# A change to a kernel

A Trainium2 kernel in raw Bass. Each change is traced through the code before it is run; then its result is given, and at the end why.

## The inputs

From the reference program:

~~~python
D_MODEL = 1024
BATCH = 1
SEQ = 512
DEPTH = 1
DEC_BATCH = 8
DEC_SEQ = 1
PAST_LEN = 4096
PAGE_SIZE = 128
N_META = 16
MIX_WIDTH = D_MODEL
SSM_WIDTH = MIX_WIDTH // 2
CONV_WIDTH = MIX_WIDTH - SSM_WIDTH
SSM_GROUP_CH = 16
SSM_GROUPS = SSM_WIDTH // SSM_GROUP_CH
SSM_STATE = 64
CONV_HEADS = 8
CONV_HEAD_DIM = CONV_WIDTH // CONV_HEADS
CONV_K = 3
N_EXPERTS = 32
TOP_K = 4
D_FF = D_MODEL
SWIGLU_LIMIT = 7.0
SWIGLU_ALPHA = 1.702
MOE_BLOCK = 128
EPS = 1e-5
DT_MIN = 1e-3
DT_MAX = 1e-1
kernel_name = "hymba_s5_shortconv_moe_step"
~~~

The reference program's inputs, by name, type and shape:

~~~text
x_prompt: float32 [1, 512, 1024]
x_sample: float32 [8, 1, 1024]
state_ssm_re: float32 [1, 8, 32, 64]
state_ssm_im: float32 [1, 8, 32, 64]
state_conv: float32 [1, 8, 2, 512]
meta_tokens: float32 [16, 1024]
norm_mix: float32 [1, 1024]
w_in: float32 [1, 1024, 2048]
ssm_a_re: float32 [1, 32, 64]
ssm_a_im: float32 [1, 32, 64]
ssm_log_dt: float32 [1, 32]
ssm_b_re: float32 [1, 32, 64, 16]
ssm_b_im: float32 [1, 32, 64, 16]
ssm_c_re: float32 [1, 32, 16, 64]
ssm_c_im: float32 [1, 32, 16, 64]
ssm_d: float32 [1, 512]
w_glu: float32 [1, 512, 512]
b_glu: float32 [1, 512]
conv_w: float32 [1, 3, 512]
norm_out_ssm: float32 [1, 512]
norm_out_conv: float32 [1, 512]
w_out: float32 [1, 1024, 1024]
norm_ffn: float32 [1, 1024]
w_router: float32 [1, 1024, 32]
b_router: float32 [1, 32]
w_gate_up: float32 [1, 32, 1024, 2048]
b_gate_up: float32 [1, 32, 2048]
w_down: float32 [1, 32, 1024, 1024]
b_down: float32 [1, 32, 1024]
norm_final: float32 [1024]
~~~

## The kernel

This version passes the check below. Parts that the changes do not touch are left out, as marked.

~~~python
import math
from contextlib import ExitStack
import concourse.bass as bass
from concourse import mybir
F32 = mybir.dt.float32
F32R = mybir.dt.float32r
BF16 = mybir.dt.bfloat16
I32 = mybir.dt.int32
U32 = mybir.dt.uint32
ALU = mybir.AluOpType
ACT = mybir.ActivationFunctionType
AX_X = mybir.AxisListType.X
P = 128
D = 1024
KD = D // P
NMETA, SEQ, NDEC = 16, 512, 8
NPROMPT = NMETA + SEQ
TOK = NPROMPT + NDEC
# ... lines 19 to 21 left out
MT = W // P
GROUPS, GCH, NS = 32, 16, 64
GP = GROUPS // 2
# ... lines 25 to 29 left out
E = 32
# ... lines 31 to 33 left out
LIMIT = 7.0
ALPHA = 1.702
# ... lines 36 to 52 stand in the diff
NOVER = TOK * TOPK // Q_SLOTS + 1
Q_TILES = TOK // Q_SLOTS + 1
# ... lines 55 to 57 left out
SLOTS = 6
MISS = 4096.0
# ... lines 60 to 71 left out
def hybrid_step(nc, a, out):
    scratch = {
        "u": nc.dram_tensor("u_shuffle", [W, CH, YC], F32).ap(),
        "hf": nc.dram_tensor("ffn_in", [TOK, D], F32).ap(),
        "acc": nc.dram_tensor("token_sums", [TOK, D], F32).ap(),
        "bias": nc.dram_tensor("bias_rows", [E, 4, 3, 512], BF16).ap(),
    }
    with ExitStack() as ctx:
        def sb(stack, name, shape, dt=F32):
            return stack.enter_context(nc.sbuf_tensor(name, shape, dt))
        def sem(name):
            return ctx.enter_context(nc.semaphore(name))
        bank = [ctx.enter_context(nc.psum_tensor(f"bank{i}", [P, 512], F32)) for i in range(8)]
        keep = {
            "x": sb(ctx, "x", [P, NT, D]),
            "ident": sb(ctx, "ident", [P, P]),
            "ones": sb(ctx, "ones_col", [P, 1]),
            "conv_ss": sb(ctx, "conv_ss", [P, NT]),
            "pcol": sb(ctx, "pcol", [P, PC]),
                "ring_lo": sb(ctx, "ring_lo", [P, 16, 1024]),
        }
        with ExitStack() as st:
# ... lines 94 to 100 left out
            with ExitStack() as s2:
# ... lines 102 to 104 left out
                landed = keep["landed"]
                experts(nc, a, out, scratch, s2, sb, sem, bank, keep, mid, tables, landed)
def mixer(nc, a, out, scratch, stack, sb, sem, bank, keep, mid):
    def buf(name, shape, dt=F32):
        return sb(stack, name, shape, dt)
    x, ident = keep["x"], keep["ident"]
# ... lines 111 to 145 left out
    FIRST = ((0, 2), (2, 3), (3, NT))
# ... lines 147 to 172 left out
    NM, CW, NOS, NOC, DS, BG = 0, 8, 20, 24, 28, 32
# ... lines 174 to 180 left out
    x_in = [sem(f"m_x_in{i}") for i in range(NT)]
# ... lines 182 to 632 left out
        def done(ins):
            count[0] += 1
            ins.then_inc(dve_step, 1)
            dve.wait_ge(dve_step, count[0])
# ... lines 637 to 695 left out
        mag, rho, kk, r, hh, h2, sn, vs, t0, t1, cs, er, ei, er2, ei2, nr, den, cr, ci = (sm[:, i, :] for i in range(19))
        are, aim, dre, dim = (par[:, i, :] for i in range(4))
        BIG = 12582912.0
# ... lines 699 to 779 left out
        def wide(v):
            return v.rearrange("p (g t h) -> p g t h", g=GP, t=CH)
# ... lines 782 to 908 left out
def loop_tables(stack, sb):
    return {
        "rank": sb(stack, "rank", [P, NT, E]),
        "slotval": sb(stack, "slotval", [P, NT, E, 2, 3], BF16),
        "iota_s": sb(stack, "iota_s", [P, P]),
        "iota_h": sb(stack, "iota_h", [P, P]),
        "iota_q": sb(stack, "iota_q", [P, P]),
        "one_b": sb(stack, "one_b", [P, 1], BF16),
        "bias": sb(stack, "bias", [P, 512], BF16),
# ... lines 918 to 920 left out
        "spare": sb(stack, "spare", [P, 1]),
        "zero": sb(stack, "zero", [P, 1]),
        "full": sb(stack, "full", [P, 1]),
# ... lines 924 to 933 stand in the diff
        src = a["w_gate_up"][0].rearrange("e (p k) n -> e p k n", p=P)[e, :, 2 * j:2 * j + 2, :]
        dst = keep["ring_lo"][:, 4 * j:4 * j + 4, :].rearrange("p (k u) n -> p k (u n)", k=2)
# ... lines 936 to 940 left out
def bias_load(eng, scratch, tb, e, c):
    return eng.dma_start(tb["bias"][32 * c:32 * c + 3, :], scratch["bias"][e, c])
def bias_load_small(eng, scratch, rows_b, e, c):
    src = scratch["bias"].rearrange("e (f h) r (u n) -> e h u r f n", f=2, u=2)[e, c // 2, c % 2]
    return eng.dma_start(rows_b[32 * c:32 * c + 3, :].rearrange("r (f n) -> r f n", f=2), src)
# ... lines 946 to 949 left out
def router(nc, a, scratch, stack, sb, sem, bank, keep, mid, tb):
    def buf(name, shape, dt=F32):
        return sb(stack, name, shape, dt)
    x, ident = keep["x"], keep["ident"]
    ymix, cmix, w_out = mid["ymix"], mid["cmix"], mid["w_out"]
    xg, onehot = loop_views(mid)[0], loop_views(mid)[1]
    sq = buf("sq", [P, MT, TOK])
    gffn = buf("gffn", [P, D])
    hf = buf("hf", [P, 2, D])
# ... lines 959 to 962 left out
    tri = buf("tri", [P, P], BF16)
    mixv = buf("mixv", [P, 3, 2 * NT])
    row = buf("row", [P, 5, NT])
    lg = buf("lg", [P, NT, E])
    top = buf("top", [P, NT, 8])
# ... lines 968 to 973 stand in the diff
    gate = buf("gate", [P, NT, E])
# ... lines 975 to 982 left out
    tokv = buf("tokv", [P, NT])
# ... lines 984 to 989 stand in the diff
    pos_rank_i = buf("pos_rank_i", [P, NPOS], I32)
    pos_rank = buf("pos_rank", [P, NPOS])
    order_row = buf("order_row", [E, E])
# ... lines 993 to 997 left out
    by_size = buf("by_size", [E, 1])
    at_pos = buf("at_pos", [E, NPOS], BF16)
    cap = buf("cap", [E, 2])
    left_over = buf("left_over", [E, 1])
    tiles_in = buf("tiles_in", [E, Q_TILES])
    extra = buf("extra", [E, 1])
    extra_b = buf("extra_b", [E, 1], BF16)
    before = buf("before", [E, 1])
# ... lines 1006 to 1015 left out
    keep["landed"] = [sem(f"landed{j}") for j in range(LOADS)]
    keep["loop"] = {n: sem("e_" + n) for n in "onehot idx x_in xT_psum x_hi x_lo w_hi w_lo sel_psum bias_used".split()}
    e = keep["loop"]
    keep["rest"] = {"onehot": (s["consts"], 1), "sel_psum": (s["first_psum"], 1), "sel": (s["mix_var"], 1), "row": (s["mix_root"], 1),
                    "idx": (s["wr"], 1), "x_in": (sem("rest_x_in"), 0), "xT": (s["count_psum"], 1), "x_s": (s["xg_clear"], 1),
                    "sums": (s["upto_psum"], 1), "clip": (s["extra"], 1), "sig": (s["tabs"], 1), "h": (s["held"], 1),
                    "hT": (s["rank_psum"], NT), "h_s": (s["exp"], NT), "y_psum": (s["x_var"], NT), "y_sb": (s["x_root"], NT),
                    "stored": (sem("rest_stored"), 0), "used": (s["mask"], NT), "bias": (s["wr_in"], 32)}
# ... lines 1024 to 1027 left out
    bias_in, bias_in0 = keep["spent"]["bias_in"]
    acc_set, acc_set0 = keep["spent"]["acc_set"]
    bdn_in, bdn_in0 = keep["spent"]["bdn_in"]
    keep["bd_added"] = sem("bd_added")
# ... lines 1032 to 1042 stand in the diff
        if q == 0:
            o = 32 * (2 * h + c)
# ... lines 1045 to 1047 left out
    def _(sp):
        sp.dma_start(w_r[:], a["w_router"][0].rearrange("(k p) e -> p k e", p=P)).then_inc(s["wr_in"], 16)
        sp.dma_start(b_r[:], a["b_router"].to_broadcast([P, E])).then_inc(s["wr_in"], 16)
# ... lines 1051 to 1055 left out
        for q, i in enumerate(TILES):
            if q == Q:
                sp.wait_ge(s["mm"], 4 * Q + 3)
                for j in (4, 5):
                    weight_load(sp, a, keep, mid, 0, j).then_inc(keep["landed"][j], 16)
            sp.wait_ge(s["x_new"], 2 * q + 2)
            sp.dma_start(scratch["acc"][i * P:i * P + rows(i), :], x[0:rows(i), i, :]).then_inc(acc_set, 16)
            sp.wait_ge(s["hf"], q + 1)
# ... lines 1064 to 1070 stand in the diff
        sp.wait_ge(e["x_in"], 16)
        for j in range(6, LOADS):
            weight_load(sp, a, keep, mid, 0, j).then_inc(keep["landed"][j], 16)
    @block.gpsimd
    def _(pool):
        g = nc.gpsimd
        steps = [0]
        def done(ins):
            steps[0] += 1
# ... lines 1080 to 1094 stand in the diff
            pool.dma_start(bq[c * E:(c + 1) * E, :], a["b_gate_up"][0][:, c * 512:(c + 1) * 512]).then_inc(s["bias_in"], 16)
        done(g.memset(tb["one_b"][:], 1.0))
        pool.wait_ge(s["bias_in"], 64)
# ... lines 1098 to 1103 left out
        for c in range(4):
            pool.dma_start(scratch["bias"][:, c], bparts[c * E:(c + 1) * E]).then_inc(s["bias_set"], 16)
        pool.wait_ge(s["bias_set"], 16 * 4)
        pool.wait_ge(s["mm"], 4 * NT)
        g.memset(xg, 0.0).then_inc(s["xg_clear"], 1)
        pool.wait_ge(s["xg_clear"], 1)
# ... lines 1110 to 1117 stand in the diff
        def near_rsqrt(out, half, v, signal):
            count[0] += 1
# ... lines 1120 to 1122 left out
        def take_xT(q):
            n = rows(TILES[q])
            act.wait_ge(s["xT_psum"], q + 1)
# ... lines 1126 to 1182 left out
        act.wait_ge(s["hf"], NT)
# ... lines 1184 to 1189 left out
        act.wait_ge(s["gT_psum"], 2)
# ... lines 1191 to 1203 stand in the diff
            i, n = TILES[0], rows(TILES[0])
# ... lines 1205 to 1303 left out
        nc.tensor.transpose(bank[3][:, 0:P], gate4[:, Q].rearrange("p c e -> p (c e)"), ident[:]).then_inc(s["gT_psum"], 1)
# ... lines 1305 to 1313 left out
        for i in range(NT):
            last = nc.tensor.matmul(bank[6][:, 208:214], onehot[:, i, :], tb["slotval"][:, i, 0, :, :].rearrange("p b c -> p (b c)"),
# ... lines 1316 to 1329 stand in the diff
    def _(dve):
        v = nc.vector
        steps = [0]
        def done(ins):
            steps[0] += 1
            ins.then_inc(s["step"], 1)
            dve.wait_ge(s["step"], steps[0])
# ... lines 1337 to 1352 left out
        v.tensor_reduce(fold[:], ident[:].rearrange("p (c e) -> p e c", c=P // E), AX_X, ALU.add)
        dve.wait_ge(s["mix_root"], 1)
        done(newton(mixv[:, 0], mixv[:, 1], mixv[:, 2]))
# ... lines 1356 to 1386 stand in the diff
            dve.wait_ge(s["mm"], 4 * q + 2 * h + 1)
# ... lines 1388 to 1390 left out
        def variance(q):
            i, n = TILES[q], rows(TILES[q])
            dve.wait_ge(s["xsq"], 2 * q + 2)
            v.tensor_scalar(row[0:n, 2, i:i + 1], row[0:n, 0, i:i + 1], row[0:n, 1, i:i + 1], EPS, ALU.add, ALU.add).then_inc(s["x_var"], 1)
# ... lines 1395 to 1406 left out
        def pick_experts(q):
# ... lines 1408 to 1421 left out
                v.tensor_reduce(mask_b[:, i, :], eqk[:], AX_X, ALU.max).then_inc(s["mask"], 1)
# ... lines 1423 to 1429 stand in the diff
            dve.wait_ge(s["mask"], q + 1)
# ... lines 1431 to 1450 left out
        def positions():
# ... lines 1452 to 1454 left out
            done(v.scalar_tensor_tensor(out=key_col[:], in0=bank[6][0:E, 240:241], scalar=float(E), in1=order_col[:], op0=ALU.mult, op1=ALU.add))
            done(v.tensor_scalar(larger[:], key_row[:], key_col[:, 0:1], None, ALU.is_gt))
            done(v.tensor_reduce(by_size[:], larger[:], AX_X, ALU.add))
# ... lines 1458 to 1471 stand in the diff
            v.tensor_copy(tb["pos_i"][:], bank[7][:, 200:200 + NPOS])
            done(v.tensor_copy(before[:], bank[7][0:E, NT * E + 1:NT * E + 2]))
            v.tensor_scalar(begun[:], nth[0:E, 0:NB], before[:, 0:1], None, ALU.is_ge)
            v.tensor_tensor(first_b[:], cap[:, 0:1], before[:], ALU.subtract)
            done(v.tensor_tensor(upto[:], before[:], extra[:], ALU.add))
            v.scalar_tensor_tensor(out=held[:], in0=nth[0:E, 0:NB], scalar=upto[:, 0:1], in1=begun[:], op0=ALU.is_lt, op1=ALU.mult).then_inc(s["held"], 1)
            dve.wait_ge(e["sel_psum"], 1)
            v.tensor_copy(tb["over_i"][:, 0, :], bank[6][:, 256:256 + NB])
# ... lines 1480 to 1494 stand in the diff
        dve.wait_ge(s["wr_in"], 32)
        v.tensor_tensor(w_r[:], w_r[:], keep["pcol"][:, PC_NF:PC_NF + KD].unsqueeze(2).to_broadcast([P, KD, E]), ALU.mult).then_inc(s["wr"], 1)
# ... lines 1497 to 1522 left out
        dve.wait_ge(s["ranked"], NT)
# ... lines 1524 to 1530 stand in the diff
    def buf(name, shape, dt=F32):
# ... lines 1532 to 1543 stand in the diff
    xg, onehot = loop_views(mid)
    yo = yflat[:, D:2 * D]
    g_sb, u_sb, h_sb = (cflat[:, c * 512:(c + 1) * 512] for c in range(3))
    idx_next, zero = tb["idx_next"], tb["zero"]
    sel = buf("sel", [P, 2])
# ... lines 1549 to 1563 left out
    x_in = keep["x_in"]
    t = {n: v[0] for n, v in keep["spent"].items()}
    t0 = {n: v[1] for n, v in keep["spent"].items()}
# ... lines 1567 to 1578 left out
    def raw(j):
        if j < 16:
            k, half = SWEEP[j]
# ... lines 1582 to 1592 stand in the diff
        more = more_blocks(eng) if more is None else more
# ... lines 1594 to 1600 left out
    def expert_at(eng, q):
        return eng.value_load(tb["pos_i"][0:1, bass.ds(q, 1)], min_val=0, max_val=E - 1)
    @block.sync
    def _(sp):
# ... lines 1605 to 1612 left out
        def load_behind_wide(e, q, lq, small=False):
            (bias_rows_small if small else bias_rows)(e, q)
            for j in range(LOADS):
                sp.wait_ge(s["w_lo"], UNITS * lq + (4, 8, 14, 16, 18, 20, 22, 24)[j])
                weight_load(sp, a, keep, mid, e, j).then_inc(landed[j], 16)
        def load_behind_small(e, q, sq, small=False):
            (bias_rows_small if small else bias_rows)(e, q)
            for j in range(LOADS):
                sp.wait_ge(t["s_used"], t0["s_used"] + LOADS * sq + (j + 1))
                weight_load(sp, a, keep, mid, e, j).then_inc(landed[j], 16)
        def load_behind_rest(e, q, lq):
            bias_rows_small(e, q)
            for j in range(LOADS):
                sp.wait_ge(s["w_lo"], UNITS * lq + (4, 8, 14, 16, 18, 20, 22, 24)[j])
                if j % 4 < 3:
                    sp.wait_ge(r["used"], r0["used"] + 3 * (j // 4) + j % 4 + 1)
                else:
# ... lines 1630 to 1637 stand in the diff
            load_behind_wide(expert_at(sp, q + 2), q + 2, i + WIDES[run], not extra)
        with sp.Fori(0, PAIRS[0] - 1) as i:
# ... lines 1640 to 1676 left out
    def _(pool):
        pool.sem_inc(s["y_out"], 1)
        def gather(q, parts=1):
            pool.wait_ge(s["idx"], q + 1)
            pool.sem_inc(t["turns"], 1)
            nc.gpsimd.indirect_dma_start(xg[:, 0:D // parts], None, row_parts["hf", parts],
                                         bass.IndirectOffsetOnAxis(ap=idx_next[:, 0:1].bitcast(U32), axis=0),
                                         bounds_check=parts * TOK - 1, oob_is_err=False).then_inc(s["x_in"], 16)
        def scatter(q, side, parts=1):
            pool.wait_ge(s["y_sb"], q + 1)
            pool.sem_inc(t["turns"], 1)
            nc.gpsimd.indirect_dma_start(row_parts["acc", parts], bass.IndirectOffsetOnAxis(ap=row_cur[:, side:side + 1].bitcast(U32), axis=0),
                                         yo[:, 0:D // parts], None, bounds_check=parts * TOK - 1, oob_is_err=False,
                                         compute_op=ALU.add).then_inc(s["y_stored"], 16)
# ... lines 1691 to 1693 left out
        def gather_rest():
            pool.wait_ge(r["idx"], r0["idx"] + 1)
            pool.sem_inc(t["turns"], 1)
            nc.gpsimd.indirect_dma_start(x_rest, None, row_parts["hf", 4],
                                         bass.IndirectOffsetOnAxis(ap=rest_idx[:, 0:1].bitcast(U32), axis=0),
                                         bounds_check=4 * TOK - 1, oob_is_err=False).then_inc(r["x_in"], 16)
        def scatter_rest():
            pool.wait_ge(r["y_sb"], r0["y_sb"] + 1)
            pool.sem_inc(t["turns"], 1)
            nc.gpsimd.indirect_dma_start(row_parts["acc", 4], bass.IndirectOffsetOnAxis(ap=rest_idx[:, 0:1].bitcast(U32), axis=0),
                                         y_rest, None, bounds_check=4 * TOK - 1, oob_is_err=False,
# ... lines 1705 to 1710 left out
        def add_bias(q):
            i = TILES[q]
            pool.wait_ge(keep["bd_sb"], 2 * (q + 1))
            pool.dma_start(scratch["acc"][i * P:i * P + rows(i), :], keep["x"][0:rows(i), i, :], accum_op=ALU.add).then_inc(keep["bd_added"], 16)
        for q in range(3):
            add_bias(q)
        gather(1)
# ... lines 1718 to 1724 stand in the diff
        def pair(run, i, side, next_parts=2):
            q = RUNS[run] + 2 * i
            gather(q + 1)
            added(q - 1)
            scatter(q, side, 2)
# ... lines 1730 to 1736 stand in the diff
        added(FIRST_EXTRA - 1)
        scatter(FIRST_EXTRA, 0)
# ... lines 1739 to 1772 left out
    def _(act):
        def split(loads, lq, j, first=False):
            if j >= 16 and j % 2 == 0:
                act.wait_ge(landed[j // 2 - 4], 16 * loads)
            elif j < 16 and SWEEP[j][1] == 0 and SWEEP[j][0] % 2 == 0:
                act.wait_ge(landed[SWEEP[j][0] // 2], 16 * loads)
            if not first:
                act.wait_ge(s["w_used"], UNITS * lq + (j + 1 - SLOTS))
            nc.scalar.activation(high(j), raw(j), ACT.Copy).then_inc(s["w_hi"], 1)
# ... lines 1782 to 1807 left out
        def wide(q, side, lq, next_parts, loads):
            for j in range(SLOTS, UNITS):
                if j == 17:
                    gated(q, lq, 0)
                elif j == 20:
                    take_h(q, 0)
                elif j == 21:
                    gated(q, lq, 1)
                elif j == 23:
                    take_h(q, 1)
                split(loads, lq, j)
            if next_parts == 4:
                take_x_quarter(q + 1)
            elif next_parts == 2:
                take_x_small(q + 1)
            else:
                split(loads + 1, lq + 1, 0)
                take_x(q + 1)
                for j in range(1, SLOTS):
                    split(loads + 1, lq + 1, j)
            act.wait_ge(s["w_used"], UNITS * lq + UNITS)
            take_y(q, side, [4, 5], [512, 512])
# ... lines 1830 to 1838 left out
        def wide_with_rest(q, side, lq, loads):
# ... lines 1840 to 1856 left out
            take_y(q, side, [4, 5], [512, 512])
# ... lines 1858 to 1864 stand in the diff
                else:
                    act.wait_ge(t["s_used"], t0["s_used"] + LOADS * sq + 4)
                c = slice(256 * half, 256 * half + 256)
# ... lines 1868 to 1884 stand in the diff
            act.wait_ge(s["hT_psum"], 2 * q + 2)
            nc.scalar.activation(h_s[:, 0:2, :].rearrange("p j t -> p (j t)"), turned[:, 0:256], ACT.Copy).then_inc(s["h_hi"], 2)
        def quarter(q, sq, side=0):
            quarter_hidden(q, sq, bank[5])
            act.wait_ge(t["s_used"], t0["s_used"] + LOADS * sq + LOADS)
# ... lines 1890 to 1904 stand in the diff
        with act.Fori(0, PAIRS[1]) as i:
            pair(1, i, 1)
# ... lines 1907 to 1935 left out
    def _(pe):
# ... lines 1937 to 1976 left out
                last = nc.tensor.matmul(bank[b][:], tb["one_b"][32 * c:32 * c + 3, 0:1].to_broadcast([3, P]),
                                        tb["bias"][32 * c:32 * c + 3, :], start=True, stop=False)
# ... lines 1979 to 1983 left out
                last = nc.tensor.matmul(bank[0][32 * c:32 * c + 32, :], tb["one_b"][32 * c:32 * c + 3, 0:1].to_broadcast([3, 32]),
                                        tb["bias"][32 * c:32 * c + 3, :], start=True, stop=False)
# ... lines 1986 to 1990 left out
                nc.tensor.matmul(bank[7][32 * c:32 * c + 32, :], tb["one_b"][32 * c:32 * c + 3, 0:1].to_broadcast([3, 32]),
                                 bias_rest[32 * c:32 * c + 3, :], start=True, stop=False)
# ... lines 1993 to 1996 left out
                last = nc.tensor.matmul(bank[2 * half][64 * u:64 * u + 64, :], tb["one_b"][32 * c:32 * c + 3, 0:1].to_broadcast([3, 64]),
                                        tb["bias"][32 * c:32 * c + 3, :], start=True, stop=False)
            last.then_inc(s["bias_used"], 1)
        def wide(q, lq, e_next, next_parts):
            pe.wait_ge(s["x_lo"], lq + 1)
            for j in range(UNITS):
                if j == 6:
                    select(e_next, q + 1)
                if j == 14:
                    h_transposes(q, 0)
                if j == 16:
                    pe.wait_ge(s["h_lo"], 2 * lq + 1)
                    pe.wait_ge(s["y_free"], q + 1)
                if j == 18:
                    pe.wait_ge(s["idx"], q + 2)
                    h_transposes(q, 1)
                if j == 20:
                    pe.wait_ge(s["h_lo"], 2 * lq + 2)
                    x_transposes(q + 1, next_parts)
                    {1: set_bias, 2: set_bias_small, 4: set_bias_quarter}[next_parts](q + 1)
                products(lq, j)
# ... lines 2018 to 2111 left out
        def quarter(q, sq, loads, e_next, warm=False):
# ... lines 2113 to 2130 left out
        def small(q, sq, loads, e_next, with_rest=False):
            pe.wait_ge(t["x_s"], t0["x_s"] + sq + 1)
            for k, half in SWEEP:
                if half == 0 and k % 2 == 0:
                    pe.wait_ge(landed[k // 2], 16 * loads)
                if half == 1 and k == 7:
                    pe.wait_ge(s["y_free"], q + 1)
                    small_h_transposes(q, 0)
                small_gate_up(sq, half, k)
                if half == 0 and k == 1:
                    select(e_next, q + 1)
                if with_rest and half == 0 and k == 3:
                    select_rest(e_next)
            pe.wait_ge(s["h_hi"], 2 * q + 1)
            for k in range(KD):
                if k % 2 == 0:
                    pe.wait_ge(landed[4 + k // 2], 16 * loads)
                if k == 3:
                    small_h_transposes(q, 1)
                if k == 4:
                    pe.wait_ge(s["h_hi"], 2 * q + 2)
                    pe.wait_ge(s["idx"], q + 2)
                    x_transposes(q + 1, 1)
                    set_bias(q + 1)
                    if with_rest:
                        rest_x_transposes()
                small_down(k)
# ... lines 2158 to 2170 stand in the diff
        with pe.Fori(0, PAIRS[1]) as i:
            pair(1, i)
# ... lines 2173 to 2186 left out
    def _(dve):
# ... lines 2188 to 2195 left out
            v.tensor_reduce(sel[:], bank[b][:, 0:6].rearrange("p (a c) -> p a c", a=2), AX_X, ALU.add).then_inc(t["sel"], 1)
            dve.wait_ge(t["sel"], t0["sel"] + q + 1)
            if parts > 1:
                v.tensor_scalar(row_f[:], sel[:, 0:1], MISS, tb["spare"][:, 0:1], ALU.add, ALU.min).then_inc(t["row"], 1)
            else:
                v.tensor_scalar(idx_next[:], sel[:, 0:1], MISS, tb["spare"][:, 0:1], ALU.add, ALU.min).then_inc(s["idx"], 1)
        def part_row(sq, parts):
            dve.wait_ge(t["row"], t0["row"] + sq + 1)
            v.tensor_scalar(idx_next[:], row_f[:], float(parts), tb["upper" if parts == 2 else "quarter"][:, 0:1], ALU.mult, ALU.add).then_inc(s["idx"], 1)
# ... lines 2205 to 2208 left out
        def split(lq, j):
            dve.wait_ge(s["w_hi"], UNITS * lq + (j + 1))
            v.tensor_tensor(low(j), raw(j), high(j).bitcast(F32), ALU.subtract).then_inc(s["w_lo"], 1)
# ... lines 2212 to 2235 left out
        def next_slots(q, side, parts, sq, blocks_back=2, b=7):
            if blocks_back == 1:
                dve.wait_ge(s["y_out"], q + 1)
            elif blocks_back == 2:
                dve.wait_ge(s["y_out"], q)
            keep_slots(q, side)
            take_slots(q + 1, parts, b)
            if parts > 1:
                part_row(sq, parts)
        def wide(q, side, lq, e_next, next_parts, next_sq=None, blocks_back=2):
            pick(e_next, zero[:, 0:1], next_parts)
            for j in range(SLOTS, UNITS):
                if j == 11:
                    next_slots(q, side, next_parts, next_sq, blocks_back)
                elif j == 17:
                    swiglu(q, lq, 0)
                elif j == 20:
                    take_h(q, 0)
                elif j == 21:
                    swiglu(q, lq, 1)
                elif j == 23:
                    take_h(q, 1)
                split(lq, j)
            if next_parts == 1:
                split(lq + 1, 0)
                take_x(lq + 1)
                for j in range(1, SLOTS):
                    split(lq + 1, j)
        def rest_slots(e):
            v.scalar_tensor_tensor(out=onehot, in0=tb["rank"][:, :, bass.ds(e, 1)].to_broadcast([P, NT, P]), scalar=tb["full"][:, 0:1],
                                   in1=tb["iota_q"][:].unsqueeze(1).to_broadcast([P, NT, P]),
                                   op0=ALU.subtract, op1=ALU.is_equal).then_inc(r["onehot"], 1)
            dve.wait_ge(r["sel_psum"], r0["sel_psum"] + 1)
            v.tensor_reduce(rest_sel[:], bank[7][:, 8:14].rearrange("p (a c) -> p a c", a=2), AX_X, ALU.add).then_inc(r["sel"], 1)
            dve.wait_ge(r["sel"], r0["sel"] + 1)
# ... lines 2271 to 2279 stand in the diff
            small_swiglu(q, 1)
            split(lq, 0)
            split(lq, 1)
            take_x(lq)
            for j in range(2, SLOTS):
                split(lq, j)
# ... lines 2286 to 2314 left out
        def quarter(q, sq, e_next, base):
            pick(e_next, base, 4)
            quarter_swiglu(q)
            next_slots(q, 0, 4, sq + 1, blocks_back=1)
        def over(b):
# ... lines 2320 to 2334 stand in the diff
        with dve.Fori(0, PAIRS[1]) as i:
            pair(1, i, 1)
# ... lines 2337 to 2349 left out
        def done(ins):
            count[0] += 1
            ins.then_inc(t["step"], 1)
            dve.wait_ge(t["step"], t0["step"] + count[0])
# ... lines 2354 to 2389 left out
~~~

## The check

Each version is built for the chip and then run in the instruction-level simulator with its race detector on. The run must end, and the outputs must be finite and agree with the reference within bounds. A version can fail by a data race, a semaphore race, a deadlock, NaN or inf, wrong values, a read of memory that it has not written, or a refusal by the build. The simulator fills memory that was never written with NaN and refuses most reads of bytes that still belong to an earlier tile. The race detector takes semaphore waits and drains, with what follows from them, as order. Queue order serves between TensorE's matmuls and transposes, except in the row-tile case below; on another engine it does not order a compute instruction's write after an earlier compute instruction's read, whatever the distance. It also counts as data races, when nothing orders them, two engines on one PSUM bank and 32-partition quadrant, reads included; two matmuls from different row tiles of one tiling mode into one bank and quadrant; and two Pool instructions in which different Q7 cores both read or both write the same 16 partitions, the cores being counted from each operand's start partition. A wait on an engine's compute instruction covers its earlier compute instructions. Most reads of SBUF or PSUM bytes last written under another tensor's name are refused, padding included.

## Change 1, to the kernel above

~~~diff
--- before.py
+++ after.py
@@ -36,17 +36,17 @@
 GATE_MAX = LIMIT / (1.0 + math.exp(-ALPHA * LIMIT))
 S_SLOTS = P // 2
 Q_SLOTS = P // 4
-PAIRS = (3, 3, 3, 3)
-FIRST_EXTRA = 2 + 2 * PAIRS[0]
+PAIRS = (4, 3, 3, 3)
+FIRST_EXTRA = 2 * PAIRS[0]
 TOP = FIRST_EXTRA + 2 + 2 * PAIRS[1]
 SECOND_EXTRA = TOP + 1 + 2 * PAIRS[2]
 FINAL = SECOND_EXTRA + 2 + 2 * PAIRS[3]
 NPOS = FINAL + 1
-SMALL_RANK = sum(PAIRS) + 5
+SMALL_RANK = sum(PAIRS) + 4
 QUARTER_RANK = E - 2
-RUNS = (2, FIRST_EXTRA + 1, TOP + 1, SECOND_EXTRA + 1)
+RUNS = (0, FIRST_EXTRA + 1, TOP + 1, SECOND_EXTRA + 1)
 SMALLS = (0, PAIRS[0], PAIRS[0] + PAIRS[1] + 1, PAIRS[0] + PAIRS[1] + PAIRS[2] + 1)
-WIDES = (2, PAIRS[0] + 3, PAIRS[0] + PAIRS[1] + 4, PAIRS[0] + PAIRS[1] + PAIRS[2] + 5)
+WIDES = (0, PAIRS[0] + 1, PAIRS[0] + PAIRS[1] + 2, PAIRS[0] + PAIRS[1] + PAIRS[2] + 3)
 TOP_WIDE, BEFORE_TOP = WIDES[2] - 1, SMALLS[2] - 1
 LAST_SMALL = sum(PAIRS) + 2
 REST_AFTER = {0: 0, 1: 1, 4: 2, 5: 3, 8: 4, 9: 5, 10: 6, 11: 7}
@@ -924,10 +924,7 @@
         "upper": sb(stack, "upper", [P, 1]),
         "quarter": sb(stack, "quarter", [P, 1]),
         "idx_next": sb(stack, "idx_next", [P, 1], I32),
-        "x_hi": sb(stack, "x_hi", [P, KD, P], F32R),
-        "x_lo": sb(stack, "x_lo", [P, KD, P], F32R),
-        "w_hi0": sb(stack, "w_hi0", [P, 1, 1024], F32R),
-        "w_lo0": sb(stack, "w_lo0", [P, 1, 1024], F32R),
+        "x_s": sb(stack, "x_s", [P, MT, P]),
     }
 def weight_load(eng, a, keep, mid, e, j):
     if j < 4:
@@ -968,6 +965,7 @@
     topi = buf("topi", [P, NT, 8], U32)
     topf = buf("topf", [P, NT, 8])
     iota_i = buf("iota_i", [P, P], I32)
+    iota_c = buf("iota_c", [P, P])
     eqk = buf("eqk", [P, E, TOPK])
     mask_b = buf("mask_b", [P, NT, E], BF16)
     some = buf("some", [P, E])
@@ -984,6 +982,7 @@
     tok_i = buf("tok_i", [P, NT], I32)
     valid = buf("valid", [P, 1])
     sel0 = buf("sel0", [P, 1])
+    row0 = buf("row0", [P, 1])
     bq = buf("bq", [P, 512])
     bparts = buf("bparts", [P, 3, 512], BF16)
     count = buf("count", [E, 1])
@@ -1032,11 +1031,11 @@
     keep["tiles"] = TILES
     BD_BANK = [1, 2, 3, 4, 5, 0, 1, 2, 3, 5]
     BD_AFTER = {6: 1, 7: 2, 9: 5}
-    XT_BANK = (4, 7)
+    x_small = keep["spent"]["x_s"][0]
+    row_in, row_in0 = keep["spent"]["row"]
     RT = 1.0 / math.sqrt(D)
     NB = NOVER + 1
     BIG = 2.0 ** 20
-    unit0 = keep["ring_lo"][:, :, :].rearrange("p (k u) (f n) -> p k u f n", k=KD, f=2)[:, 0, :, 0, :]
     block = stack.enter_context(nc.Block())
     def w_out_psum(q, h, c):
         n = rows(TILES[q])
@@ -1064,7 +1063,7 @@
             sp.dma_start(scratch["hf"][i * P:i * P + rows(i), :], hf[0:rows(i), q % 2, :]).then_inc(hf_stored[q % 2], 16)
         sp.wait_ge(s["bias_set"], 16 * 4)
         for c in range(4):
-            bias_load(sp, scratch, tb, 0, c).then_inc(bias_in, 16)
+            bias_load_small(sp, scratch, tb["bias"], 0, c).then_inc(bias_in, 16)
         for c in range(2):
             sp.wait_ge(hf_stored[c], 16 * len(range(c, NT, 2)))
         sp.wait_ge(acc_set, acc_set0 + 16 * NT)
@@ -1080,15 +1079,16 @@
             ins.then_inc(s["pool_step"], 1)
             pool.wait_ge(s["pool_step"], steps[0])
         g.iota(iota_i[:], pattern=[[1, P]], base=0, channel_multiplier=0)
-        g.iota(pos_rank_i[:, 0:2], pattern=[[2, 2]], base=0, channel_multiplier=0)
         for run, n in enumerate(PAIRS):
             pairs = pos_rank_i[:, RUNS[run]:RUNS[run] + 2 * n].rearrange("p (i a) -> p a i", a=2)
-            g.iota(pairs[:, 0], pattern=[[1, n]], base=SMALL_RANK + SMALLS[run], channel_multiplier=0)
-            g.iota(pairs[:, 1], pattern=[[1, n]], base=WIDES[run] + 1 - run // 2, channel_multiplier=0)
-        g.iota(pos_rank_i[:, FIRST_EXTRA:FIRST_EXTRA + 1], pattern=[[0, 1]], base=WIDES[1], channel_multiplier=0)
-        g.iota(pos_rank_i[:, TOP - 1:TOP], pattern=[[0, 1]], base=SMALL_RANK + BEFORE_TOP, channel_multiplier=0)
+            skip = 1 if run == 0 else 0
+            g.iota(pairs[:, 0, skip:n], pattern=[[1, n - skip]], base=SMALL_RANK - 1 + SMALLS[run] + skip, channel_multiplier=0)
+            g.iota(pairs[:, 1], pattern=[[1, n]], base=WIDES[run] + 2 - run // 2, channel_multiplier=0)
+        g.iota(pos_rank_i[:, FIRST_EXTRA:FIRST_EXTRA + 1], pattern=[[0, 1]], base=WIDES[1] + 1, channel_multiplier=0)
+        g.iota(pos_rank_i[:, TOP - 1:TOP], pattern=[[0, 1]], base=SMALL_RANK - 1 + BEFORE_TOP, channel_multiplier=0)
         g.iota(pos_rank_i[:, TOP:TOP + 1], pattern=[[0, 1]], base=1, channel_multiplier=0)
-        g.iota(pos_rank_i[:, SECOND_EXTRA:SECOND_EXTRA + 1], pattern=[[0, 1]], base=WIDES[3] - 1, channel_multiplier=0)
+        g.iota(pos_rank_i[:, SECOND_EXTRA:SECOND_EXTRA + 1], pattern=[[0, 1]], base=WIDES[3], channel_multiplier=0)
+        g.iota(pos_rank_i[:, 0:1], pattern=[[0, 1]], base=0, channel_multiplier=0)
         g.iota(pos_rank_i[:, FINAL - 1:NPOS], pattern=[[1, 2]], base=E - 2, channel_multiplier=0)
         g.iota(tok_i[:], pattern=[[P, NT]], base=0, channel_multiplier=1).then_inc(s["tabs"], 1)
         for c in range(4):
@@ -1110,8 +1110,9 @@
         for c in range(2):
             pool.wait_ge(hf_stored[c], 16 * len(range(c, NT, 2)))
         pool.wait_ge(e["idx"], 1)
-        g.indirect_dma_start(xg, None, scratch["hf"], bass.IndirectOffsetOnAxis(ap=tb["idx_next"][:, 0:1].bitcast(U32), axis=0),
-                             bounds_check=TOK - 1, oob_is_err=False).then_inc(e["x_in"], 16)
+        g.indirect_dma_start(xg[:, 0:D // 2], None, scratch["hf"].rearrange("t (c d) -> (t c) d", c=2),
+                             bass.IndirectOffsetOnAxis(ap=tb["idx_next"][:, 0:1].bitcast(U32), axis=0),
+                             bounds_check=2 * TOK - 1, oob_is_err=False).then_inc(e["x_in"], 16)
     @block.scalar
     def _(act):
         count = [0]
@@ -1191,13 +1192,10 @@
         nc.scalar.activation(gT[:, Q * P:NT * P], bank[3][:, 0:P], ACT.Copy).then_inc(s["gT"], 1)
         for j in range(5, 2 * Q):
             take_bias(j)
-        act.wait_ge(keep["landed"][0], 16)
-        nc.scalar.activation(tb["w_hi0"][:, 0, :].rearrange("p (u n) -> p u n", u=2), unit0, ACT.Copy).then_inc(e["w_hi"], 1)
         for j in range(2 * Q, 2 * NT):
             take_bias(j)
-        for h in range(2):
-            act.wait_ge(*((s["gT_psum"], 3), (e["xT_psum"], 1))[h])
-            nc.scalar.activation(tb["x_hi"][:, 4 * h:4 * h + 4, :].rearrange("p k t -> p (k t)"), bank[XT_BANK[h]][:], ACT.Copy).then_inc(e["x_hi"], 1)
+        act.wait_ge(e["xT_psum"], 1)
+        nc.scalar.activation(tb["x_s"][:, :, :].rearrange("p j t -> p (j t)"), bank[4][:], ACT.Copy).then_inc(x_small, 1)
     @block.tensor
     def _(pe):
         def project_small():
@@ -1316,14 +1314,14 @@
                                     start=(i == 0), stop=(i == NT - 1))
         last.then_inc(e["sel_psum"], 1)
         pe.wait_ge(e["x_in"], 16)
-        for h in range(2):
-            for k in range(4 * h, 4 * h + 4):
-                last = nc.tensor.transpose(bank[XT_BANK[h]][:, (k % 4) * P:(k % 4 + 1) * P], xg[:, k * P:(k + 1) * P], ident[:])
-            last.then_inc(s["gT_psum"] if h == 0 else e["xT_psum"], 1)
+        for k in range(4):
+            last = nc.tensor.transpose(bank[4][:, k * P:(k + 1) * P], xg[:, k * P:(k + 1) * P], ident[:])
+        last.then_inc(e["xT_psum"], 1)
         pe.wait_ge(keep["bd_sb"], 9)
         pe.wait_ge(bias_in, bias_in0 + 64)
-        for c, b in enumerate((0, 2, 1, 3)):
-            last = nc.tensor.matmul(bank[b][:], tb["one_b"][32 * c:32 * c + 3, 0:1].to_broadcast([3, P]),
+        for c in (0, 2, 1, 3):
+            half, u = c // 2, c % 2
+            last = nc.tensor.matmul(bank[2 * half][64 * u:64 * u + 64, :], tb["one_b"][32 * c:32 * c + 3, 0:1].to_broadcast([3, 64]),
                                     tb["bias"][32 * c:32 * c + 3, :], start=True, stop=False)
         last.then_inc(e["bias_used"], 1)
     @block.vector
@@ -1356,31 +1354,34 @@
         slotval = tb["slotval"]
         def tables():
             dve.wait_ge(s["tabs"], 1)
-            v.tensor_copy(tb["iota_s"][:], iota_i[:])
-            v.tensor_copy(tb["iota_h"][:].rearrange("p (h c) -> p h c", h=2), iota_i[:, 0:S_SLOTS].unsqueeze(1).to_broadcast([P, 2, S_SLOTS]))
+            v.tensor_copy(iota_c[:], iota_i[:])
+            v.tensor_copy(tb["iota_s"][:].rearrange("p (e f b) -> p e f b", e=16, f=2), iota_i[:].rearrange("p (b f e) -> p e f b", e=16, f=2))
+            v.tensor_copy(tb["iota_h"][:].rearrange("p (h a b) -> p h a b", h=2, b=4),
+                          iota_i[:, 0:S_SLOTS].rearrange("p (b a) -> p a b", b=4).unsqueeze(1).to_broadcast([P, 2, S_SLOTS // 4, 4]))
             done(v.tensor_copy(tokv[:], tok_i[:]))
             v.tensor_scalar(valid[:], tokv[:, NT - 1:NT], float(TOK), None, ALU.is_lt)
-            v.tensor_scalar(tri[:], tb["iota_s"][:], tokv[:, 0:1], None, ALU.is_gt)
+            v.tensor_scalar(tri[:], iota_c[:], tokv[:, 0:1], None, ALU.is_gt)
             done(v.memset(slotval[:], 0.0))
             for i in range(NT):
                 v.memset(slotval[:, i, :, 0, 0], i * P - MISS)
             v.memset(tb["zero"][:], 0.0)
             v.memset(tb["full"][:], float(P))
-            v.tensor_copy(tb["iota_q"][:].rearrange("p (c s) -> p c s", c=4), iota_i[:, 0:Q_SLOTS].unsqueeze(1).to_broadcast([P, 4, Q_SLOTS]))
+            v.tensor_copy(tb["iota_q"][:].rearrange("p (c a b) -> p c a b", c=4, b=4),
+                          iota_i[:, 0:Q_SLOTS].rearrange("p (b a) -> p a b", b=4).unsqueeze(1).to_broadcast([P, 4, Q_SLOTS // 4, 4]))
             v.tensor_scalar(tb["upper"][:], tokv[:, 0:1], S_SLOTS - 0.5, None, ALU.is_gt)
             v.tensor_scalar(tb["quarter"][:], tokv[:, 0:1], Q_SLOTS - 0.5, None, ALU.is_gt)
             v.tensor_copy(expert_b[:], tokv[0:E, 0:1])
             v.tensor_scalar(order_col[:], tokv[0:E, 0:1], 0.5, BIG, ALU.is_lt, ALU.mult)
-            v.tensor_scalar(order_row[:], tb["iota_s"][0:E, 0:E], 0.5, BIG, ALU.is_lt, ALU.mult)
+            v.tensor_scalar(order_row[:], iota_c[0:E, 0:E], 0.5, BIG, ALU.is_lt, ALU.mult)
             done(v.tensor_copy(pos_rank[:], pos_rank_i[:]))
             for c in (2, 3):
                 done(v.scalar_tensor_tensor(out=tb["quarter"][:], in0=tokv[:, 0:1], scalar=c * Q_SLOTS - 0.5, in1=tb["quarter"][:], op0=ALU.is_gt, op1=ALU.add))
             v.tensor_tensor(order_col[:], order_col[:], tokv[0:E, 0:1], ALU.subtract)
-            v.tensor_tensor(order_row[:], order_row[:], tb["iota_s"][0:E, 0:E], ALU.subtract)
+            v.tensor_tensor(order_row[:], order_row[:], iota_c[0:E, 0:E], ALU.subtract)
             v.tensor_scalar(tb["spare"][:], tokv[:, 0:1], float(TOK), None, ALU.add)
             done(v.tensor_copy(slotval[:, :, :, 0, 1], tokv[:, 0:1].unsqueeze(2).to_broadcast([P, NT, E])))
         rank = tb["rank"]
-        iota_e = tb["iota_s"][:, 0:E]
+        iota_e = iota_c[:, 0:E]
         def residual(q, h):
             i, n = TILES[q], rows(TILES[q])
             xv = x[0:n, i, h * 512:(h + 1) * 512]
@@ -1423,7 +1424,7 @@
             v.tensor_tensor(gate[:, i, :], lg[:, i, :], top[:, i, 0:1].to_broadcast([P, E]), ALU.subtract).then_inc(s["sub"], 1)
         def slot_rows(lo, hi):
             return v.scalar_tensor_tensor(out=onehot[:, lo:hi, :], in0=rank[:, lo:hi, 0:1].to_broadcast([P, hi - lo, P]), scalar=tb["zero"][:, 0:1],
-                                          in1=tb["iota_s"][:].unsqueeze(1).to_broadcast([P, hi - lo, P]), op0=ALU.subtract, op1=ALU.is_equal)
+                                          in1=tb["iota_h"][:].unsqueeze(1).to_broadcast([P, hi - lo, P]), op0=ALU.subtract, op1=ALU.is_equal)
         def take_ranks(q):
             i = TILES[q]
             dve.wait_ge(s["rank_psum"], q + 1)
@@ -1458,14 +1459,15 @@
             v.tensor_scalar(at_pos[:], pos_rank[0:E, :], by_size[:, 0:1], None, ALU.is_equal)
             v.tensor_scalar(cap[:, 0:1], by_size[:], SMALL_RANK - 0.5, float((P - S_SLOTS) // Q_SLOTS), ALU.is_lt, ALU.mult)
             done(v.tensor_scalar(cap[:, 1:2], by_size[:], 1.0, 1.0, ALU.is_equal, ALU.add))
+            v.scalar_tensor_tensor(out=cap[:, 0:1], in0=by_size[:], scalar=0.5, in1=cap[:, 0:1], op0=ALU.is_gt, op1=ALU.mult)
             done(v.scalar_tensor_tensor(out=cap[:, 1:2], in0=by_size[:], scalar=QUARTER_RANK - 0.5, in1=cap[:, 1:2], op0=ALU.is_lt, op1=ALU.add))
             done(v.tensor_tensor(cap[:, 0:1], cap[:, 0:1], cap[:, 1:2], ALU.add))
             done(v.scalar_tensor_tensor(out=left_over[:], in0=cap[:, 0:1], scalar=-float(Q_SLOTS), in1=count[:], op0=ALU.mult, op1=ALU.add))
-            done(v.tensor_scalar(tiles_in[:], tb["iota_s"][0:E, 0:Q_TILES], float(Q_SLOTS), left_over[:, 0:1], ALU.mult, ALU.is_lt))
+            done(v.tensor_scalar(tiles_in[:], iota_c[0:E, 0:Q_TILES], float(Q_SLOTS), left_over[:, 0:1], ALU.mult, ALU.is_lt))
             done(v.tensor_reduce(extra[:], tiles_in[:], AX_X, ALU.add))
             v.tensor_copy(extra_b[:], extra[:]).then_inc(s["extra"], 1)
         def overflow_tables():
-            nth = tb["iota_s"]
+            nth = iota_c
             positions()
             gate_parts(Q)
             dve.wait_ge(s["upto_psum"], 1)
@@ -1480,15 +1482,6 @@
             v.tensor_scalar(tb["over_i"][:, 1, :], bank[6][:, 256 + NB:256 + 2 * NB], 0.5, None, ALU.is_gt)
             done(v.tensor_tensor(over_f[:], bank[6][:, 256 + 2 * NB:256 + 3 * NB], nth[:, 0:NB], ALU.add))
             v.tensor_scalar(tb["over_base"][:], over_f[:], float(Q_SLOTS), None, ALU.mult)
-            dve.wait_ge(e["w_hi"], 1)
-            v.tensor_tensor(tb["w_lo0"][:, 0, :].rearrange("p (u n) -> p u n", u=2), unit0,
-                            tb["w_hi0"][:, 0, :].rearrange("p (u n) -> p u n", u=2).bitcast(F32), ALU.subtract).then_inc(e["w_lo"], 1)
-            for h in range(2):
-                dve.wait_ge(e["x_hi"], h + 1)
-                c = slice(4 * h, 4 * h + 4)
-                last = v.tensor_tensor(tb["x_lo"][:, c, :].rearrange("p k t -> p (k t)"), bank[XT_BANK[h]][:],
-                                       tb["x_hi"][:, c, :].rearrange("p k t -> p (k t)").bitcast(F32), ALU.subtract)
-            last.then_inc(e["x_lo"], 1)
         dve.wait_ge(keep["x_again"], 16 * NT)
         residual(0, 0)
         residual(0, 1)
@@ -1524,7 +1517,9 @@
         slot_rows(TILES[Q], TILES[Q] + 1).then_inc(e["onehot"], 1)
         dve.wait_ge(s["first_psum"], 1)
         done(v.tensor_reduce(sel0[:], bank[6][:, 200:203], AX_X, ALU.add))
-        v.tensor_scalar(tb["idx_next"][:], sel0[:], MISS, tb["spare"][:, 0:1], ALU.add, ALU.min).then_inc(e["idx"], 1)
+        v.tensor_scalar(row0[:], sel0[:], MISS, tb["spare"][:, 0:1], ALU.add, ALU.min).then_inc(row_in, 1)
+        dve.wait_ge(row_in, row_in0 + 1)
+        v.tensor_scalar(tb["idx_next"][:], row0[:], 2.0, tb["upper"][:, 0:1], ALU.mult, ALU.add).then_inc(e["idx"], 1)
         gates(Q)
         overflow_tables()
 def experts(nc, a, out, scratch, stack, sb, sem, bank, keep, mid, tb, landed):
@@ -1532,12 +1527,13 @@
         return sb(stack, name, shape, dt)
     ident = keep["ident"]
     ring_lo, ring_hi = keep["ring_lo"], mid["w_out"]
-    w_hi = buf("w_hi", [P, SLOTS - 1, 1024], F32R)
-    w_lo = buf("w_lo", [P, SLOTS - 1, 1024], F32R)
-    x_hi, x_lo = tb["x_hi"], tb["x_lo"]
+    w_hi = buf("w_hi", [P, SLOTS, 1024], F32R)
+    w_lo = buf("w_lo", [P, SLOTS, 1024], F32R)
+    x_hi = buf("x_hi", [P, KD, P], F32R)
+    x_lo = buf("x_lo", [P, KD, P], F32R)
     h_hi = buf("h_hi", [P, KD, P], F32R)
     h_lo = buf("h_lo", [P, KD, P], F32R)
-    x_s = buf("x_s", [P, MT, P])
+    x_s = tb["x_s"]
     h_s = buf("h_s", [P, MT, P])
     yflat = mid["ymix"][:, :, :].rearrange("p m t -> p (m t)")
     cflat = mid["cmix"][:, :, :].rearrange("p m t -> p (m t)")
@@ -1582,11 +1578,9 @@
             return gu[:, k, :, half, :]
         return ring_hi[:, j - 16, :].rearrange("p (u n) -> p u n", u=2)
     def high(j):
-        slot = j % SLOTS
-        return (tb["w_hi0"][:, 0, :] if slot == 0 else w_hi[:, slot - 1, :]).rearrange("p (u n) -> p u n", u=2)
+        return w_hi[:, j % SLOTS, :].rearrange("p (u n) -> p u n", u=2)
     def low(j):
-        slot = j % SLOTS
-        return (tb["w_lo0"][:, 0, :] if slot == 0 else w_lo[:, slot - 1, :]).rearrange("p (u n) -> p u n", u=2)
+        return w_lo[:, j % SLOTS, :].rearrange("p (u n) -> p u n", u=2)
     def more_blocks(eng):
         return eng.value_load(tb["over_i"][0:1, 1, 0:1], min_val=0, max_val=1)
     def overflow(eng, work, more=None):
@@ -1630,8 +1624,6 @@
                     done = ("sums", "y_psum")[j // 4]
                     sp.wait_ge(r[done], r0[done] + 1)
                 weight_load(sp, a, keep, mid, e, j).then_inc(landed[j], 16)
-        load_behind_wide(expert_at(sp, 1), 1, 0)
-        load_behind_wide(expert_at(sp, 2), 2, 1, True)
         def pair_loads(run, i, extra=False):
             q = RUNS[run] + 2 * i
             load_behind_small(expert_at(sp, q + 1), q + 1, i + SMALLS[run])
@@ -1718,7 +1710,7 @@
         for q in range(3, NT):
             add_bias(q)
         pool.wait_ge(keep["bd_added"], 16 * NT)
-        scatter(0, 0)
+        scatter(0, 0, 2)
         gather(2, 2)
         added(0)
         scatter(1, 1)
@@ -1730,7 +1722,7 @@
             gather(q + 2, next_parts)
             added(q)
             scatter(q + 1, 1 - side)
-        with pool.Fori(0, PAIRS[0] - 1) as i:
+        with pool.Fori(1, PAIRS[0] - 1) as i:
             pair(0, i, 0)
         pair(0, PAIRS[0] - 1, 0, 1)
         gather(FIRST_EXTRA + 1, 2)
@@ -1858,7 +1850,7 @@
         def take_x_rest():
             act.wait_ge(r["xT"], r0["xT"] + 1)
             nc.scalar.activation(xs_rest[:, :, :].rearrange("p j t -> p (j t)"), bank[5][:, 0:256], ACT.Copy).then_inc(r["x_s"], 1)
-        def small(q, side, sq, loads, lq, with_rest=False):
+        def small(q, side, sq, loads, lq, with_rest=False, first=False):
             for half in range(2):
                 if half == 0:
                     act.wait_ge(t["s_first"], t0["s_first"] + sq + 1)
@@ -1868,17 +1860,17 @@
                 nc.scalar.activation(g_sb[:, c], bank[2 * half][:, 0:256], ACT.Gelu_apprx_sigmoid).then_inc(s["sig"], 1)
                 act.wait_ge(s["hT_psum"], 2 * q + half + 1)
                 nc.scalar.activation(h_s[:, 2 * half:2 * half + 2, :].rearrange("p j t -> p (j t)"), bank[5][:, c], ACT.Copy).then_inc(s["h_hi"], 1)
-            split(loads + 1, lq, 0)
-            split(loads + 1, lq, 1)
+            split(loads + 1, lq, 0, first)
+            split(loads + 1, lq, 1, first)
             take_x(q + 1)
-            split(loads + 1, lq, 2)
-            split(loads + 1, lq, 3)
+            split(loads + 1, lq, 2, first)
+            split(loads + 1, lq, 3, first)
             if with_rest:
                 take_x_rest()
             act.wait_ge(t["s_used"], t0["s_used"] + LOADS * sq + LOADS)
             take_y(q, side, [4], [512])
-            split(loads + 1, lq, 4)
-            split(loads + 1, lq, 5)
+            split(loads + 1, lq, 4, first)
+            split(loads + 1, lq, 5, first)
         def quarter_hidden(q, sq, turned):
             act.wait_ge(t["s_used"], t0["s_used"] + LOADS * sq + 4)
             nc.scalar.activation(g_sb[:, 0:256], bank[0][:, 0:256], ACT.Gelu_apprx_sigmoid).then_inc(s["sig"], 2)
@@ -1890,15 +1882,13 @@
             take_y(q, side, [4], [256])
             take_x_quarter(q + 1)
         act.sem_inc(s["y_free"], 1)
-        for j in range(1, SLOTS):
-            split(1, 0, j, first=True)
-        wide(0, 0, 0, 1, 1)
-        wide(1, 1, 1, 2, 2)
         def pair(run, i, side, next_parts=2):
             q = RUNS[run] + 2 * i
             small(q, side, i + SMALLS[run], q + 1, i + WIDES[run])
             wide(q + 1, 1 - side, i + WIDES[run], next_parts, q + 2)
-        with act.Fori(0, PAIRS[0] - 1) as i:
+        small(0, 0, 0, 1, 0, first=True)
+        wide(1, 1, 0, 2, 2)
+        with act.Fori(1, PAIRS[0] - 1) as i:
             pair(0, i, 0)
         pair(0, PAIRS[0] - 1, 0, 1)
         wide(FIRST_EXTRA, 0, WIDES[1] - 1, 2, FIRST_EXTRA + 1)
@@ -2158,13 +2148,12 @@
         def over(b):
             set_bias_quarter(b + NPOS)
             quarter(b + NPOS, b + (LAST_SMALL + 1), b + (NPOS + 1), over_expert(pe, b + 1))
-        wide(0, 0, expert_at(pe, 1), 1)
-        wide(1, 1, expert_at(pe, 2), 2)
         def pair(run, i, next_parts=2):
             q = RUNS[run] + 2 * i
             small(q, i + SMALLS[run], q + 1, expert_at(pe, q + 1))
             wide(q + 1, i + WIDES[run], expert_at(pe, q + 2), next_parts)
-        with pe.Fori(0, PAIRS[0] - 1) as i:
+        pair(0, 0)
+        with pe.Fori(1, PAIRS[0] - 1) as i:
             pair(0, i)
         pair(0, PAIRS[0] - 1, 1)
         wide(FIRST_EXTRA, WIDES[1] - 1, expert_at(pe, FIRST_EXTRA + 1), 2)
@@ -2271,9 +2260,9 @@
             v.tensor_scalar(rest_row[:], rest_sel[:, 0:1], MISS, tb["spare"][:, 0:1], ALU.add, ALU.min).then_inc(r["row"], 1)
             dve.wait_ge(r["row"], r0["row"] + 1)
             v.tensor_scalar(rest_idx[:], rest_row[:], 4.0, tb["quarter"][:, 0:1], ALU.mult, ALU.add).then_inc(r["idx"], 1)
-        def small(q, side, lq, e_next, with_rest=False):
+        def small(q, side, lq, e_next, with_rest=False, blocks_back=2):
             pick(e_next, zero[:, 0:1], 1)
-            next_slots(q, side, 1, None)
+            next_slots(q, side, 1, None, blocks_back)
             if with_rest:
                 rest_slots(e_next)
             small_swiglu(q, 0)
@@ -2320,15 +2309,13 @@
             quarter(b + NPOS, b + (LAST_SMALL + 1), over_expert(dve, b + 1), tb["over_base"][:, bass.ds(b + 1, 1)])
         dve.wait_ge(s["sel_psum"], 1)
         v.tensor_reduce(sel[:], bank[6][:, 208:214].rearrange("p (a c) -> p a c", a=2), AX_X, ALU.add).then_inc(t["sel"], 1)
-        for j in range(1, SLOTS):
-            split(0, j)
-        wide(0, 0, 0, expert_at(dve, 1), 1, blocks_back=0)
-        wide(1, 1, 1, expert_at(dve, 2), 2, 0)
         def pair(run, i, side, next_parts=2):
             q = RUNS[run] + 2 * i
             small(q, side, i + WIDES[run], expert_at(dve, q + 1))
             wide(q + 1, 1 - side, i + WIDES[run], expert_at(dve, q + 2), next_parts, i + (SMALLS[run] + 1))
-        with dve.Fori(0, PAIRS[0] - 1) as i:
+        small(0, 0, 0, expert_at(dve, 1), blocks_back=0)
+        wide(1, 1, 0, expert_at(dve, 2), 2, SMALLS[0] + 1)
+        with dve.Fori(1, PAIRS[0] - 1) as i:
             pair(0, i, 0)
         pair(0, PAIRS[0] - 1, 0, 1)
         wide(FIRST_EXTRA, 0, WIDES[1] - 1, expert_at(dve, FIRST_EXTRA + 1), 2, SMALLS[1])
~~~

### Trace

1. Hunks in order.
 - Constants: PAIRS, FIRST_EXTRA, SMALL_RANK, RUNS, WIDES; SMALLS follows.
 - `loop_tables`: `x_hi`, `x_lo`, `w_hi0`, `w_lo0` leave, `x_s` enters.
 - Router buffers: `iota_c`, `row0` added; `XT_BANK`, `unit0` dropped; aliases `x_small`, `row_in` to spent semaphores.
 - SP: first bias load becomes `bias_load_small`.
 - Pool: iotas of `pos_rank_i`; half-row gather into `xg[:, 0:D // 2]`.
 - ACT: `w_hi`/`x_hi` preparation replaced by one copy bank 4 -> `x_s`.
 - PE: four transposes into bank 4; bias matmuls into banks 0 and 2.
 - DVE: permuted iotas, `iota_c` for natural order, `cap` change, `w_lo`/`x_lo` tail removed, `row0` step.
 - Experts: `w_hi`, `w_lo` with six slots, local `x_hi`/`x_lo`; `high`/`low`; the first two wide blocks become a peeled small/wide pair on SP, Pool, ACT, PE, DVE.

2. Constants. FIRST_EXTRA = 8, TOP = 16, SECOND_EXTRA = 23, FINAL = 31, NPOS = 32, all as before. SMALL_RANK = 13 + 4 = 17, as before. SMALLS = (0, 4, 8, 11), WIDES = (0, 5, 9, 13). Wide indices run 0..3 at q = 1,3,5,7, then 4 at q = 8 (WIDES[1]-1), 5..7, TOP 8, 9..11, 12, 13..15. Smalls run 0..3, 4..6, 7 (BEFORE_TOP) at position 15, 8..10, 11..13, then 14 and 15 = LAST_SMALL. Both sequences are contiguous.

3. Does every position get one rank? Run 0: positions 2,4,6 get 17,18,19 (base 17 - 1 + 0 + 1, three values); 1,3,5,7 get 2..5. Position 8 gets 6. Run 1: 20..22 and 7..9. Position 15 gets 23, TOP gets 1. Run 2: 24..26 and 10..12. Position 23 gets 13. Run 3: 27..29 and 14..16. Position 0 gets 0, and 30, 31 get 30, 31. All 32 ranks appear once and every column is written before `tabs`. The Pool writes do not overlap, so no write race arises.

4. Capacity. Expert 0 has rank 0 and now runs with 64 slots. `cap[:, 0:1]` is 2 for rank < 16.5, then multiplied by rank > 0.5, so rank 0 gives 0 + 1 + 1 = 2 quarters = 64; rank 1 gives 2 + 2 + 1 = 5; ranks 2..16 give 4; 17..29 give 2; 30 and 31 give 1. Is the in-place update ordered? The `done` on `cap[:, 1:2]` before it covers the earlier `cap[:, 0:1]` write, and the `done` after it covers it before the add. More than 64 tokens simply become overflow quarters through `left_over`.

5. Permuted iotas. `iota_s` column e*8+f*4+b holds 32b+16f+e, a permutation of 0..127. `iota_h` holds each of 0..63 once per half, and `iota_q` each of 0..31 once per quarter, so `upper` and `quarter` still name the piece by partition. Slot identity only matters as a partition, since gather and scatter both use the same index. Uses that need natural order (`tri`, `order_row`, `iota_e`, `tiles_in`, `nth`) moved to `iota_c`, which is written before the first `done` in `tables` and read afterwards. Patterns have at most three free dimensions.

6. First gather. `slot_rows` uses `iota_h`, so `sel0` names a token per partition in both halves. `row0` is written with `then_inc(row_in, 1)`, waited at `row_in0 + 1`, then idx = 2*row + upper. Empty slots: row >= 536, idx >= 1072, above bounds_check 1071, hence skipped over a zeroed `xg`. The Trainium skill's warning that the DRAIN after every DVE op does not protect a same-engine read-after-write is met by that wait. Counts: wide(1) passes next_sq = 1, so `part_row` waits `t0["row"] + 2`; pair i = 1 passes 2; FIRST_EXTRA passes SMALLS[1] = 4. They line up with the router's single increment.

7. Transposes and `x_s`. Four 128-column transposes fill bank 4 exactly (512 fp32); ACT waits `xT_psum` 1, writes `tb["x_s"]` and increments `x_small`. PE's small(0) waits `t0["x_s"] + 1`. The name is the one experts reads. `gT_psum` loses its third increment and its only printed waiter for 3.

8. Bias matmuls. c = 0,1 write bank 0 partitions 0-63 and 64-127; c = 2,3 do the same in bank 2. Could two row tiles meet in one bank and quadrant? The quadrants are disjoint per bank, the condition the Trainium skill's PSUM page gives. Earlier contents of banks 0 and 2 were evacuated by `bd_sb` 9, since only the tenth product, on bank 5, remains. Source view [3, 2, 256] matches the destination [3, 2, 256]. `bias_in` still gains 64.

9. Loop semaphores. Router no longer touches `w_hi`, `w_lo`, `x_hi`, `x_lo`; small(0) produces units 0..5 of lq 0 through ACT `split(2, 0, j, first)` and DVE `split(0, j)`, and `take_x` for lq 0. Wide(1) on PE waits `x_lo` 1. `first` skips waits on j - 5 <= 0, harmless as slots are fresh. Middle trip i = 2: small(4) sq 2, wide(5) lq 2. Last, i = 3: small(6) sq 3, wide(7) lq 3, then FIRST_EXTRA lq 4.

10. Start deadlock? SP runs `pair_loads` from i = 0: `load_behind_small(…, 1, 0)` waits `s_used` j + 1, which PE reaches with landed at 16. ACT's first split waits landed[0] at 32, supplied after `s_used` 1. PE needs `h_hi`, which ACT issues before the splits, and `idx` 2 from DVE's next_slots. No cycle appears. `y_free` starts at 1.

11. Pool. gather(1), scatter(0,0,2), gather(2,2), added(0), scatter(1,1), then Fori i = 1,2 (q = 2,4), peeled q = 6 with gather(8,1), then gather(9,2). Each position is gathered once and scattered once. Gather(1) overwrites `xg` after idx 2, which follows select on PE, later than the first transposes. The same chain closes the rewrite of `idx_next`, because PE waited `x_in` 16 first.

12. Removed DVE tail: formerly PE's first block waited `x_lo`, following the DVE's bank 6/7 reads. Can PE's select in small(0) now collide with those reads? PE evaluates `expert_at(pe, 1)` from `tb["pos_i"]`, written in the same DVE tail, before any wait in either version, and ACT formerly wrote experts' `w_hi` after at most a landed wait in that block. The order between phases therefore comes from the boundary between blocks, not from `x_lo`; its lines are left out. Bank 5, first used by small's transposes, is additionally covered: `x_s` is incremented after ACT's last `take_bias`.

13. Space: the tables lose 14 KiB per partition and experts gain 14 KiB; router adds about half a KiB against that 14. The peak does not grow.

14. Weighing: no count, rank or slot mismatch was found. The riskiest new access is PE's first small block reading `x_s` and writing banks soon after the router; `pe.wait_ge(t["x_s"], t0["x_s"] + sq + 1)` with ACT's `then_inc(x_small, 1)` closes the data side, and the block boundary the DVE side. The remaining risk lies in left-out uses of `iota_s` or the spent semaphores. The forecast is a pass.

Verdict before the run: it passes the check (chance of passing: 82 in 100).

### Result

The version failed with a data race.

~~~text
RaceCondition: Single-core race (core 0)
READ(sel) without proper synchronization with prior op WRITE(sel) which is DVE instruction #527, but this READ is only synchronized with DVE instructions through #526.
Prior Instruction I-11027 : DVE TensorReduce wait:S[e_sel_psum]>=1 out=[dt.float32@sel_set:[[2, 128], [1, 2]]] in=[dt.float32@bank6_set+208:[[512, 128], [3, 2], [1, 3]]] op=AluOpType.add axis=AxisListType.X  update:S[r_gates]++1
Current Instruction I-11043 : DVE TensorCopy out=[dt.float32@gate_cur_set:[[2, 128], [1, 1]]] in=[dt.float32@sel_set+1:[[2, 128], [1, 1]]]  update:S[e_curd]++1
~~~

## Trying a fix

The message names DVE's `TensorReduce` #527 writing `sel`, with `r_gates` raised by one, and a `TensorCopy` reading column 1 into `gate_cur`, ordered only through #526. The writer is the reduce from `bank[6][:, 208:214]` that raises `t["sel"]`; the reader is likely in `keep_slots`, whose body is left out. DVE's `wide(0, ...)` reached `next_slots` at `j == 11`, after `split` waits on `w_hi` that likely ordered the reduce through PE and ACT. The new `small(0, 0, 0, expert_at(dve, 1), blocks_back=0)` calls `next_slots` directly after `pick`, and zero skips the `y_out` wait. Later blocks get their wait in `take_slots`, at `t0["sel"] + q + 1`; block 0 has none. The repair must supply its count, `t0["sel"] + 1`, once, before the peeled block.

~~~diff
--- before.py
+++ after.py
@@ -2314,4 +2314,5 @@
             small(q, side, i + WIDES[run], expert_at(dve, q + 1))
             wide(q + 1, 1 - side, i + WIDES[run], expert_at(dve, q + 2), next_parts, i + (SMALLS[run] + 1))
+        dve.wait_ge(t["sel"], t0["sel"] + 1)
         small(0, 0, 0, expert_at(dve, 1), blocks_back=0)
         wide(1, 1, 0, expert_at(dve, 2), 2, SMALLS[0] + 1)
~~~

The reduce itself raises `t["sel"]` to `t0["sel"] + 1`, so the wait completes without another engine and orders the write before `keep_slots`. `take_slots` for position 1 already expects two increments, so no count moves and no space is added. The remaining risk is a second fault that the first one hid, in left-out helpers such as `take_x`, `keep_slots` or `small_swiglu` now that a small block comes first. A pass is more likely than not. Chance of passing: 77 in 100.

The patched version passed the check.

The run confirms that the one added wait removes the race and that no second fault lay behind it for the check; the patched version was not run on a chip. The wait cures the fault: it waits for an increment that the reduce makes in either version. It moves no count and gives up no part of the change. The cause guessed at the left-out `keep_slots` and at what `split` ordered, and marked both as likely.

## Why change 1 failed

The deciding rule, from the check and the message, is that queue order does not order this DVE read after the DVE's own write; only a wait or a drain, with what follows from it, does.

Before the change, a chain through `split` most likely protected the copy. `split(0, 10)` waits for `w_hi` 11; ACT's unit 10 waits for `w_used` 5; PE's unit 4 presumably needs `w_lo` 5 (`products` is not printed), which DVE raised after the reduce.

Chip harm is unclear: the Trainium skill's VectorE page reports stale same-engine reads, but also that one intervening DVE op removes them. `pick` lies between; its body is not printed.

The trace in hindsight. No step visited DVE's `small(0, ...)` from the reduce to `keep_slots`. Step 9 followed unit counts and called the skipped waits "harmless as slots are fresh", which concerns ACT's `first`. Step 10 named DVE's `next_slots` only as the source of `idx` 2. Neither asked what ordered the first use of `sel`.

Step 12 weighed the `x_lo` order lost with the router tail, but not the waits lost with `for j in range(1, SLOTS): split(0, j)` and the wide block's splits before `j == 11`.

The printed code was enough to raise the question: the slot-taking code overwrites `sel`, so the first reduce must be consumed before it, in `pick` or `keep_slots`. With `blocks_back=0` no printed wait stands there, though the bodies of both are left out.

Step 1 names SP among the engines with a peeled pair, but SP only drops its two `load_behind_wide` calls and keeps its loop from 0, as step 10 has it; the race does not turn on this.

Step 14's riskiest access, PE reading `x_s`, was not the one that failed, and its remaining risk, uses of `iota_s` or the spent semaphores, was not where the fault lay. Step 6 applied the very read-after-write rule to `row0` and did not carry it to `sel`. The 14 KiB exchange in step 13 recounts correctly.

To carry over. When a peeled first block is replaced by one that reaches a read sooner, list the waits on that same engine between the last setup write and the read. A cross-engine round trip in the old block may have been the only order for a same-engine read after write.
